# A change to a kernel

A Trainium2 kernel in raw Bass for eight cores. Each change is traced through the code before it is run; then its result is given, and at the end why.

## The inputs

From the reference program:

~~~python
D_MODEL = 1024
BATCH = 4
SEQ = 4096
DEPTH = 1
D_MIX = D_MODEL
W_A = D_MIX // 2
W_B = D_MIX - W_A
CHUNK = 128
HEADS_A = 8
DH_A = W_A // HEADS_A
SPATIAL_INIT_STD = 0.02
S5_GROUP = 16
S5_GROUPS = W_B // S5_GROUP
S5_STATE = 64
DT_MIN = 1e-3
DT_MAX = 1e-1
N_EXPERT_GROUPS = 4
EXPERTS_PER_GROUP = 8
TOP_K = 2
D_EXPERT = 256
PLE_DIM = 256
EPS = 1e-6
kernel_name = "hymba_gmlp_s5_hmoe_block"
def setup_inputs(seed: int = 0) -> dict:
    key = jax.random.key(seed)
    ks = iter(jax.random.split(key, 40))
    L, D = DEPTH, D_MODEL
    G, P, C = S5_GROUPS, S5_STATE, S5_GROUP
    NG, EPG, F = N_EXPERT_GROUPS, EXPERTS_PER_GROUP, D_EXPERT
    nrm = lambda shape, std: jax.random.normal(next(ks), shape, jnp.float32) * std
    gain = lambda shape: 1.0 + nrm(shape, 0.02)
    n_idx = jnp.arange(P, dtype=jnp.float32)
    return {
        "x": nrm((BATCH, SEQ, D), 1.0),
        "p": nrm((L, BATCH, SEQ, PLE_DIM), 1.0),
        "norm1": gain((L, D)),
        "w_in": nrm((L, D, 2 * W_A + W_B), D ** -0.5),
        "sgu_norm": gain((L, W_A)),
        "w_spatial": nrm((L, HEADS_A, CHUNK, CHUNK), SPATIAL_INIT_STD),
        "b_spatial": gain((L, HEADS_A, CHUNK)),
        "a_re": -0.5 + nrm((L, G, P), 0.01),
        "a_im": math.pi * n_idx[None, None, :] + nrm((L, G, P), 0.01),
        "log_dt": jax.random.uniform(next(ks), (L, G), jnp.float32, math.log(DT_MIN), math.log(DT_MAX)),
        "b_re": nrm((L, G, P, C), (2 * C) ** -0.5),
        "b_im": nrm((L, G, P, C), (2 * C) ** -0.5),
        "c_re": nrm((L, G, C, P), (2 * P) ** -0.5),
        "c_im": nrm((L, G, C, P), (2 * P) ** -0.5),
        "d_skip": nrm((L, W_B), 1.0),
        "w_glu": nrm((L, W_B, 2 * W_B), W_B ** -0.5),
        "b_glu": nrm((L, 2 * W_B), 0.02),
        "out_norm_a": gain((L, W_A)),
        "out_norm_b": gain((L, W_B)),
        "w_out": nrm((L, D_MIX, D), D_MIX ** -0.5),
        "norm2": gain((L, D)),
        "w_coarse": nrm((L, D, NG), D ** -0.5),
        "b_coarse": nrm((L, NG), 0.01),
        "w_fine": nrm((L, NG, D, EPG), D ** -0.5),
        "b_fine": nrm((L, NG, EPG), 0.01),
        "w_gate_e": nrm((L, NG, EPG, D, F), D ** -0.5),
        "w_up_e": nrm((L, NG, EPG, D, F), D ** -0.5),
        "w_down_e": nrm((L, NG, EPG, F, D), F ** -0.5),
        "norm3": gain((L, D)),
        "w_ple_gate": nrm((L, D, D), D ** -0.5),
        "w_ple_proj": nrm((L, PLE_DIM, D), PLE_DIM ** -0.5),
        "final_norm": gain((D,)),
    }
~~~

## The kernel

This version passes the check below. Parts that the changes do not touch are left out, as marked.

~~~python
import math
import numpy as np
import ml_dtypes
from contextlib import ExitStack
import concourse.bass as bass
import concourse.mybir as mybir
from concourse.bass_utils import run_bass_kernel_spmd
F32 = mybir.dt.float32
BF16 = mybir.dt.bfloat16
I32 = mybir.dt.int32
AF = mybir.ActivationFunctionType
ALU = mybir.AluOpType
SAME_ENG_WAIT = True
N_DMA_SEMS = 132
DMA_CLS = {"hw": (0, 12), "sw": (12, 8), "w0": (20, 8), "wl": (28, 8), "gat": (36, 8), "sct": (44, 8), "out": (52, 8), "xgat": (60, 2), "xsct": (62, 2), "xwl": (64, 2)}
# ... lines 16 to 20 left out
NB = 10
NBB = 7
NCOL = 152
NTAIL = 24
BASE = 16512
TOP = 229344
WSZ = 128 * 6144
# ... lines 28 to 30 left out
def _is_psum_key(k):
    if isinstance(k, tuple):
# ... lines 33 to 53 stand in the diff
        self.hi = hi
    def take(self, shape, dtype):
        n = 4 if dtype in (F32, I32) else 2
        for d in shape[1:]:
            n *= d
        off = self.cur
        self.cur = off + (n + 31) // 32 * 32
        assert self.cur <= self.hi, (shape, self.cur, self.hi)
        return off
class Prog:
    def __init__(self, nc):
        self.nc = nc
# ... lines 66 to 73 stand in the diff
        self.bounds = {}
        self.keep = set()
# ... lines 76 to 102 stand in the diff
        op.signal = False
        op.seq = 0
# ... lines 105 to 111 stand in the diff
            deps.update(s["pw"])
            if _is_psum_key(k):
# ... lines 114 to 127 left out
        for k in pwrites:
# ... lines 129 to 138 left out
            deps.update(s["pw"])
            deps.update(s["war"])
            s["w"].append(op.idx)
# ... lines 142 to 153 stand in the diff
            self.last[eng] = op.idx
        op.deps = deps
        self.ops.append(op)
        return op
    def barrier(self):
        deps = set(self.last.values()) | set(self.dmas_since_barrier)
        self.dmas_since_barrier = []
# ... lines 161 to 166 stand in the diff
        ops = self.ops
        def skip_same(dop, op):
            return dop.eng == op.eng and (not op.is_dma) and (dop.eng == "pe" or not SAME_ENG_WAIT)
        for op in ops:
            for d in op.deps:
                dop = ops[d]
# ... lines 173 to 187 stand in the diff
                need = {}
                for d in op.deps:
                    dop = ops[d]
                    if dop.is_dma:
                        key = ("d", dop.slot)
                        val = dop.target
                    else:
                        if skip_same(dop, op):
                            continue
                        key = ("e", dop.eng)
# ... lines 198 to 200 left out
                if op.is_dma:
                    key = ("d", op.slot)
# ... lines 203 to 205 left out
                for key, val in need.items():
                    if waited.get(key, 0) >= val:
                        continue
                    waited[key] = val
                    sem = dsem[key[1]] if key[0] == "d" else sems[key[1]]
# ... lines 211 to 214 left out
                if op.is_dma:
                    ins.then_inc(dsem[op.slot], 16)
# ... lines 217 to 228 left out
            while pos < len(st):
# ... lines 230 to 242 left out
                with eng.register(f"flag_{eng_name}_{blk}") as r:
# ... lines 244 to 249 left out
                    with eng.Else():
                        own = sum(1 for o in group if o.signal and not o.is_dma)
                        if own:
                            if seq0:
                                eng.wait_ge(sems[eng_name], seq0)
                            eng.sem_inc(sems[eng_name], own)
                        for k in sorted({o.slot for o in group if o.is_dma}):
                            if dma0.get(k, 0):
                                eng.wait_ge(dsem[k], dma0[k])
                            eng.sem_inc(dsem[k], 16 * sum(1 for o in group if o.is_dma and o.slot == k))
                waited.clear()
                waited.update(kept)
        with nc.Block() as block:
# ... lines 263 to 272 left out
            def _(e):
# ... lines 274 to 278 left out
            def _(e):
                run("sp", e)
        self.es.close()
    def _rw(self, out, ins, pw):
        reads = []
        for x in ins:
            if isinstance(x, V):
                reads.extend(x.keys)
        if pw:
# ... lines 288 to 306 stand in the diff
            kw["scale"] = self._a(scale)
        if bias is not None:
            kw["bias"] = self._a(bias)
        rw = self._rw(out, (a, scale, bias), pw)
        if accum is not None:
# ... lines 312 to 333 stand in the diff
        oap = self._a(out)
        iap = self._a(a)
# ... lines 336 to 342 stand in the diff
                                                        bounds_check=self.bounds[most], oob_is_err=False),
                 reads=list(table.keys) + list(idx.keys), writes=list(out.keys), is_dma=True, cls=cls)
    def scatter(self, table, idx, a, most, cls="sct"):
        self.add("pool", lambda e: e.indirect_dma_start(out=table.ap, out_offset=bass.IndirectOffsetOnAxis(ap=idx.ap, axis=0),
                                                        in_=a.ap, in_offset=None, bounds_check=self.bounds[most], oob_is_err=False),
                 reads=list(a.keys) + list(idx.keys), pwrites=list(table.keys), is_dma=True, cls=cls)
def pipeline(nt, stages, t0=0):
    ns = len(stages)
    for step in range(nt - t0 + ns - 1):
        for s_ in reversed(range(ns)):
            t = t0 + step - s_
# ... lines 354 to 360 stand in the diff
    din("x", [NTOK, 1024]); din("xprev", [NTOK, 1024]); din("p", [NTOK, 256])
    din("w_in", [1024, 1536]); din("w_glu", [512, 1024]); din("w_out", [1024, 1024])
# ... lines 363 to 374 left out
    yd = V(nc.dram_tensor("yd", [2 * NTOK, 1024], F32, kind="Internal").ap(), "yd")
    P.mem = Mem(BASE, TOP)
    ident = P.tile([128, 128], F32, "ident")
# ... lines 378 to 384 stand in the diff
    wts = P.tile([128, 2, 16], F32, "wts", es=es_t)
    gidx = P.tile([128, NCOL], I32, "gidx", es=es_t)
    sidx = P.tile([128, NCOL], I32, "sidx", es=es_t)
# ... lines 388 to 392 left out
    for e_ in range(NE):
        P.flags[("x", e_)] = fl[:, e_:e_ + 1]
        P.flags[("xa", e_)] = fl[:, e_:e_ + 1]
# ... lines 396 to 439 stand in the diff
            n *= d
        v = t[:, 0:n]
        if len(shape) == 3:
            return v.re("p (a b) -> p a b", a=shape[1])
        if len(shape) == 4:
            return v.re("p (a b c) -> p a b c", a=shape[1], b=shape[2])
# ... lines 446 to 456 stand in the diff
    kf = newt(); P.ts(kf, kf1, -MAGIC, ALU.add)
    LN2_HI = 0.693359375; LN2_LO = -2.12194440e-4
    r0 = newt(); P.stt(r0, kf, -LN2_HI, ldt, ALU.mult, ALU.add)
# ... lines 460 to 491 left out
    for _ in range(4):
# ... lines 493 to 505 left out
    Bbr = newt(S3); Bbi = newt(S3)
    cmul(Bbr, Bbi, kr.us(2).bc(S3), ki.us(2).bc(S3), bre, bim, S3)
    pwr = newt((128, 16, 8)); pwi = newt((128, 16, 8))
# ... lines 509 to 515 left out
    rvr = newt((128, 16, 8)); rvi = newt((128, 16, 8))
# ... lines 517 to 524 left out
    ivr = newt(); ivi = newt()
# ... lines 526 to 531 left out
    while n < NSEG:
        sh = (128, 16, n)
# ... lines 534 to 586 stand in the diff
    Xi2 = [P.tile([128, 16, NCH + 1], BF16, f"Xi{i}", es=es_a) for i in range(2)]
    xin_r = P.tile([128, 16], F32, "xin_r", es=es_a); xin_i = P.tile([128, 16], F32, "xin_i", es=es_a)
    P.add("dve", lambda e: e.memset(xin_r.ap, 0.0), writes=["xin_r"])
    P.add("dve", lambda e: e.memset(xin_i.ap, 0.0), writes=["xin_i"])
    ds2 = [P.tile([128, 8, 8, 16], BF16, f"ds_bf{i}", es=es_a) for i in range(2)]
# ... lines 592 to 608 stand in the diff
    psZ = [P.ptile([128, 512], F32, f"psZa{i}", es=es_ps) for i in range(2)]
    psA = P.ptile([128, 2, 512], F32, "psA", es=es_ps)
    psB = P.ptile([128, 2, 512], F32, "psB", es=es_ps)
# ... lines 612 to 616 left out
    def A_front(blk):
        main = blk >= 2
        src = I["x"] if main else I["xprev"]
# ... lines 620 to 653 left out
    def A_level1(blk, halves=(0, 1)):
        main = blk >= 2
        ub = Ub2[blk % 2]
        Xr = Xr2[blk % 2]; Xi = Xi2[blk % 2]
# ... lines 658 to 692 left out
    def A_out(blk, part):
        t0 = (blk % 2) * 1024
        zb = Zb2[blk % 2]; ub = Ub2[blk % 2]
        Xr = Xr2[blk % 2]; Xi = Xi2[blk % 2]
        yT = ub.re("p (ct j) c -> p ct j c", ct=4)
        if part == 0:
            for ct in range(4):
                def pY(hh, ct=ct):
                    return psZ[hh] if ct % 2 == 0 else (psAf if hh == 0 else psBf)[:, 0:512]
                ds_ = ds2[ct % 2]; yp_ = ypre2[ct % 2]
                for gl in range(8):
# ... lines 704 to 711 stand in the diff
                for hh in range(2):
                    yv = pY(hh).re("p (g j c) -> p g j c", g=4, j=8)
                    P.tt(ypv[:, hh * 4:(hh + 1) * 4], yv, ds_[:, hh * 4:(hh + 1) * 4], ALU.add, pw=True)
                P.actf(y_bf[:, :, ct * 128:(ct + 1) * 128], yp_, GELU, pw=True)
            return
        for ct in range(4):
            pq = psN_bank(ct % 2)
            for j in range(8):
                P.tr(pq[:, j * 128:(j + 1) * 128], y_bf[:, j, ct * 128:(ct + 1) * 128], identb)
# ... lines 721 to 754 left out
    A_out(2, 0)
    A_level1(3, halves=(1,))
# ... lines 757 to 765 stand in the diff
    Winu = Winuv[:, :, 0:512].rk("Winu"); Winv = Winuv[:, :, 512:1024].rk("Winv")
    P.dma(Winu, I["w_in"][:, 0:512].rearrange("(c p) f -> p c f", p=128), q="pool")
# ... lines 768 to 777 stand in the diff
    sgu_bc = P.tile([128, 512], F32, "sgu_bc", es=es_b)
    P.dma(sgu_bc, I["gvec"][5:6, 0:512].partition_broadcast(128).rearrange("p a n -> p (a n)"))
# ... lines 780 to 791 left out
    xsb = ring(2, [128, 1024], F32, "xsb"); xsb2 = ring(2, [128, 1024], F32, "xsc")
    hst = ring(2, [128, 1024], F32, "hst")
    xnbt = ring(2, [128, 1024], BF16, "xnbt"); xnTt = ring(2, [128, 8, 128], BF16, "xnTt")
    sqb = P.tile([128, 1024], BF16, "sqb", es=es_b)
    NS = 3
    ssb = [ring(NS, [128, 1], F32, f"ssb{j}_") for j in range(3)]
    stb = [ring(NS, [128, 1], F32, f"stb{j}_") for j in range(3)]
    srb = [ring(NS, [128, 1], F32, f"srb{j}_") for j in range(3)]
# ... lines 800 to 808 left out
    def hdr(t):
        return V(hd[t * 128:(t + 1) * 128, :], ("hd", t))
    def b_s0(t):
        P.dma(xsb[t % 2], I["x"][t * 128:(t + 1) * 128, :])
# ... lines 813 to 819 stand in the diff
        P.cp(xnTt[t % 2], psTt, eng="dve")
    def b_s2(t):
# ... lines 822 to 832 left out
        for hh in range(8):
# ... lines 834 to 846 left out
    def b_s7(t):
        cols = slice(t * 128, (t + 1) * 128)
        for hh in range(2):
            o = psD[:, hh * 512:(hh + 1) * 512]
            for kk in range(8):
                lhs = mTa[t % 2][:, kk, :] if kk < 4 else mixTb[:, kk - 4, cols]
                P.mm(o, lhs, Wout[:, kk, hh * 512:(hh + 1) * 512], kk == 0, kk == 7)
        P.tt(hst[t % 2], xsb2[t % 2], psD, ALU.add)
        P.dma(hdr(t), hst[t % 2])
# ... lines 856 to 867 stand in the diff
    cst = P.tile([128, 384], F32, "cst", es=es_n)
    P.dma(cst, I["cst"])
# ... lines 870 to 875 left out
    xfs = ringn(3, [128, 1024], F32, "xf")
# ... lines 877 to 886 left out
    def hk2(t):
        return hin[t % 4]
    def n_sg(t):
        P.dma(hin[t % 4], hdr(t))
        if t % 4 == 2 and NBB + t // 4 < NB:
            wload(NBB + t // 4)
    def n_s0(t):
# ... lines 894 to 900 stand in the diff
    def n_s2(t):
        for dc in range(8):
            P.tr(psH[t % 2][:, dc, :], xhi[t % 3][:, dc * 128:(dc + 1) * 128], identb)
# ... lines 904 to 908 left out
    def n_s3(t):
        terms = []
        for dc in range(8):
            terms += [(hiTt[t % 2][:, dc, :], wrh[:, dc, :]), (hiTt[t % 2][:, dc, :], wrl[:, dc, :]), (loTt[t % 2][:, dc, :], wrh[:, dc, :])]
        for n_, (l_, r_) in enumerate(terms):
# ... lines 914 to 920 stand in the diff
    def reduce_x(out, in_, op):
        P.add("dve", lambda e: e.tensor_reduce(out=out.ap, in_=in_.ap, axis=AXX, op=op),
              reads=list(in_.keys), writes=list(out.keys))
# ... lines 924 to 931 left out
    S4 = (128, 16, 4); S8 = (128, 16, 8)
# ... lines 933 to 990 left out
    slot = rt([128, 2, 16])
    for k, Mk in enumerate((M1, M2)):
        Mf = Mk.re("p t g e -> p t (g e)")
        P.tt(Mf, Mf, slots, ALU.mult)
        reduce_x(slot[:, k, :], Mf, ALU.add)
    ha = rt([128, 32]); P.ts(ha, slot.re("p k t -> p (k t)"), 1.0 / 128, ALU.mult, s2=-HB, op1=ALU.add)
# ... lines 997 to 1006 stand in the diff
            j = qd * 8 + jj
            P.ts(rh[:, jj, :], io152, hi_[:, j:j + 1], ALU.is_equal, s2=rowv[:, j:j + 1], op1=ALU.mult, pw=True)
# ... lines 1009 to 1012 left out
    row = rt([128, NCOL]); P.stt(row, psIdx[:, 0:NCOL], -1.0, emp, ALU.add, ALU.add)
    P.cp(sidx, row, eng="act")
    P.ts(emp, row, float(NTOK) - 0.5, ALU.is_gt, s2=-float(NTOK), op1=ALU.mult)
    P.tt(gidx, row, emp, ALU.add)
    P.barrier()
# ... lines 1018 to 1021 left out
    stg = ringm(3, [128, 2048], F32, "stg")
# ... lines 1023 to 1059 left out
        for hh in range(2):
# ... lines 1061 to 1066 left out
        P.blk = blk
        for c, col in enumerate(cols):
            P.gather(half(xgX, c), xnd, gidx[:, col:col + 1], NTOK - 1, cls=cls)
        P.blk = None
    def extra(cols, blk, k, scls):
        P.blk = blk
# ... lines 1073 to 1078 left out
        P.blk = None
# ... lines 1080 to 1094 left out
        e_, j = pieces[n]
        src = I["wall"][e_ * WSZ:(e_ + 1) * WSZ].rearrange("(p n) -> p n", p=128)[:, j * 2048:(j + 1) * 2048]
# ... lines 1097 to 1105 left out
    for _ in range(3):
# ... lines 1107 to 1131 left out
        for lag, fn_ in ((0, m_w), (5, m_g), (6, lambda e_: cast_point(3 * e_)), (6, m_d), (6, lambda e_: cast_point(3 * e_ + 1)), (3, m_t), (4, m_u), (6, lambda e_: cast_point(3 * e_ + 2))):
            if 0 <= st_ - lag < NE:
                fn_(st_ - lag)
    P.blk = "tail"
# ... lines 1136 to 1144 left out
    def tload(i):
        k = i % 2
        def fn(e):
            with e.register(f"tl{i}") as r:
# ... lines 1149 to 1152 left out
                got = e.get_value_cache().lookup(v * 4)
# ... lines 1154 to 1161 left out
        P.blk = "tail"
    P.blk = None
    P.keep = set()
    P.barrier()
    es_ps.close()
# ... lines 1167 to 1172 stand in the diff
        return [P.tile(shape, dt, f"{name}{i}", es=es_3) for i in range(n)]
    pst = ring3(3, [128, 256], F32, "ptst"); pbf = ring3(2, [128, 256], BF16, "pbf")
    xh3 = ring3(2, [128, 1024], BF16, "xh3"); x3T = ring3(2, [128, 8, 128], BF16, "x3T")
# ... lines 1176 to 1178 left out
    NS3 = 3
    ss3 = [ring3(NS3, [128, 1], F32, f"ss3{j}_") for j in range(2)]
    st3 = [ring3(NS3, [128, 1], F32, f"st3{j}_") for j in range(2)]
    sr3 = [ring3(NS3, [128, 1], F32, f"sr3{j}_") for j in range(2)]
# ... lines 1183 to 1187 left out
    def hk_(t):
        return hrow[t % NH]
# ... lines 1190 to 1195 left out
    def c_s0(t):
        for k in range(2):
            P.stt(hk_(t), ygs[k][t % 2], wts[:, k, t:t + 1], hk_(t), ALU.mult, ALU.add)
# ... lines 1199 to 1205 stand in the diff
        for kk in range(2):
            P.tr(pslot(t)[:, kk, :], pbf[t % 2][:, kk * 128:(kk + 1) * 128], identb)
# ... lines 1208 to 1214 left out
        for hh in range(2):
# ... lines 1216 to 1226 left out
        P.actf(sq3, hk_(t), AF.Square, accum=ss3[1][t % NS3])
# ... lines 1228 to 1232 left out
    P.barrier()
    es_ps.close()
    P.emit(final_wait_keys=["OUT"])
# ... lines 1236 to 1243 left out
    hm = np.zeros((128, 2), np.float32); hm[:64, 0] = 1; hm[64:, 1] = 1
# ... lines 1245 to 1305 left out
~~~

## The check

Each version is built for the chip and then run in the instruction-level simulator with its race detector on. The run must end, and the outputs must be finite and agree with the reference within bounds. A version can fail by a data race, a semaphore race, a deadlock, NaN or inf, wrong values, a read of memory that it has not written, or a refusal by the build. The simulator fills memory that was never written with NaN and refuses most reads of bytes that still belong to an earlier tile. The race detector takes semaphore waits and drains, with what follows from them, as order. Queue order serves between TensorE's matmuls and transposes, except in the row-tile case below; on another engine it does not order a compute instruction's write after an earlier compute instruction's read, whatever the distance. It also counts as data races, when nothing orders them, two engines on one PSUM bank and 32-partition quadrant, reads included; two matmuls from different row tiles of one tiling mode into one bank and quadrant; and two Pool instructions in which different Q7 cores both read or both write the same 16 partitions, the cores being counted from each operand's start partition. A wait on an engine's compute instruction covers its earlier compute instructions. Most reads of SBUF or PSUM bytes last written under another tensor's name are refused, padding included.

## Change 1, to the kernel above

~~~diff
--- before.py
+++ after.py
@@ -33,21 +33,31 @@
         k = k[0]
     return isinstance(k, str) and k.startswith("ps")
 class Op:
-    __slots__ = ("eng", "fn", "deps", "signal", "seq", "is_dma", "slot", "target", "idx", "blk")
+    __slots__ = ("eng", "fn", "deps", "signal", "seq", "is_dma", "slot", "target", "idx", "blk", "seg", "cls", "cost", "grp", "size")
+KEYT = {}
 class V:
-    def __init__(self, ap, keys):
+    def __init__(self, ap, keys, t=None):
         self.ap = ap
         self.keys = tuple(keys) if isinstance(keys, (list, tuple)) else (keys,)
+        self.t = t
     def __getitem__(self, idx):
-        return V(self.ap[idx], self.keys)
+        return V(self.ap[idx], self.keys, self.t)
     def rk(self, *keys):
-        return V(self.ap, keys)
+        if self.t is not None:
+            for k in keys:
+                assert KEYT.setdefault(k, self.t) == self.t, k
+        return V(self.ap, keys, self.t)
     def re(self, pattern, **kw):
-        return V(self.ap.rearrange(pattern, **kw), self.keys)
+        return V(self.ap.rearrange(pattern, **kw), self.keys, self.t)
     def bc(self, shape):
-        return V(self.ap.broadcast_to(list(shape)), self.keys)
+        return V(self.ap.broadcast_to(list(shape)), self.keys, self.t)
     def us(self, d):
-        return V(self.ap.unsqueeze(d), self.keys)
+        return V(self.ap.unsqueeze(d), self.keys, self.t)
+def _n(x):
+    n = 1
+    for d in x.ap.shape[1:]:
+        n *= d
+    return n
 class Mem:
     def __init__(self, lo, hi):
         self.cur = lo
@@ -66,8 +76,12 @@
         self.ops = []
         self.es = ExitStack()
         self.st = {}
-        self.dma_uses = [0] * N_DMA_SEMS
-        self.cls_n = {}
+        self.tiles = []
+        self.seg = 0
+        self.sched = set()
+        self.pbank = 0
+        self.grp = 0
+        self.mmg = 0
         self.mem = None
         self.blk = None
         self.flags = {}
@@ -76,27 +90,56 @@
         self.uid = 0
         self.last = {}
         self.dmas_since_barrier = []
-    def tile(self, shape, dtype, key=None, es=None):
+    def claim(self, key, lo, hi):
+        t = len(self.tiles)
+        inherit = set()
+        for old in self.tiles:
+            if old["lo"] < hi and lo < old["hi"]:
+                inherit |= old["ops"]
+                old["live"] = False
+        self.tiles.append({"lo": lo, "hi": hi, "ops": set(), "inherit": inherit, "live": True, "key": key})
+        assert key not in KEYT, key
+        KEYT[key] = t
+        return t
+    def tile(self, shape, dtype, key=None, es=None, track=True):
         self.uid += 1
         name = f"t{self.uid}"
-        t = self.nc.alloc_sbuf_tensor_at(name, list(shape), dtype, offset=(es or self.mem).take(shape, dtype))
-        return V(t[:], key or name)
+        off = (es or self.mem).take(shape, dtype)
+        n = 4 if dtype in (F32, I32) else 2
+        for d in shape[1:]:
+            n *= d
+        t = self.nc.alloc_sbuf_tensor_at(name, list(shape), dtype, offset=off)
+        key = key or name
+        return V(t[:], key, self.claim(key, off, off + n) if track else None)
     def ptile(self, shape, dtype, key=None, es=None):
         self.uid += 1
         name = f"p{self.uid}"
-        t = (es or self.es).enter_context(self.nc.psum_tensor(name, list(shape), dtype))
-        return V(t[:], key or name)
+        n = 4 if dtype in (F32, I32) else 2
+        for d in shape[1:]:
+            n *= d
+        es = es or self.es
+        t = es.enter_context(self.nc.psum_tensor(name, list(shape), dtype))
+        at = self.pbank
+        self.pbank += (n + 2047) // 2048
+        def back():
+            self.pbank = at
+        es.callback(back)
+        key = key or name
+        lo = (1 << 24) + at * 2048
+        return V(t[:], key, self.claim(key, lo, lo + (n + 2047) // 2048 * 2048))
     def _s(self, k):
         s = self.st.get(k)
         if s is None:
             s = self.st[k] = {"w": [], "r": [], "war": [], "pw": [], "pr": [], "blk": None}
+            if k in KEYT:
+                s["war"] = list(self.tiles[KEYT[k]]["inherit"])
         if self.blk != s["blk"]:
             if self.blk is not None:
                 s["pw"] = list(set(s["pw"] + s["w"]))
                 s["pr"] = list(set(s["pr"] + s["r"] + s["war"]))
             s["blk"] = self.blk
         return s
-    def add(self, eng, fn, reads=(), writes=(), pwrites=(), is_dma=False, extra_deps=(), cls=None):
+    def add(self, eng, fn, reads=(), writes=(), pwrites=(), is_dma=False, extra_deps=(), cls=None, cost=None, grp=None, size=0):
         op = Op()
         op.eng = eng
         op.fn = fn
@@ -105,7 +148,19 @@
         op.is_dma = is_dma
         op.idx = len(self.ops)
         op.blk = self.blk
+        op.seg = self.seg
+        op.cost = cost if cost is not None else {"pe": 100, "act": 500, "dve": 200, "pool": 500, "sp": 300}[eng]
+        op.size = size
+        if grp is None:
+            self.grp += 1
+            grp = self.grp
+        op.grp = grp
         deps = set(extra_deps)
+        for k in tuple(reads) + tuple(writes) + tuple(pwrites):
+            if k in KEYT:
+                tl = self.tiles[KEYT[k]]
+                assert tl["live"], k
+                tl["ops"].add(op.idx)
         for k in reads:
             s = self._s(k)
             deps.update(s["w"])
@@ -142,12 +197,7 @@
         deps.discard(op.idx)
         if is_dma:
             cls = cls or ("sw" if eng == "pool" else "hw")
-            base, cnt = DMA_CLS[cls]
-            k = self.cls_n.get(cls, 0)
-            self.cls_n[cls] = k + 1
-            op.slot = base + k % cnt
-            self.dma_uses[op.slot] += 1
-            op.target = 16 * self.dma_uses[op.slot]
+            op.cls = cls
             if cls != "w0":
                 self.dmas_since_barrier.append(op.idx)
         elif fn is not None:
@@ -161,6 +211,87 @@
         for e in ("pe", "act", "dve", "pool", "sp"):
             self.add(e, None, extra_deps=deps)
         self.st = {k: v for k, v in self.st.items() if k in self.keep}
+        for tl in self.tiles:
+            tl["ops"] = set()
+            tl["inherit"] = set()
+        self.seg += 1
+    def arrange(self, ops):
+        own = {op.idx: op for op in ops}
+        units = {}
+        for op in ops:
+            units.setdefault((op.eng, op.grp), []).append(op)
+        uid = {}
+        ulist = []
+        for u in units.values():
+            for op in u:
+                uid[op.idx] = len(ulist)
+            ulist.append(u)
+        nu = len(ulist)
+        preds = [set() for _ in range(nu)]
+        succs = [set() for _ in range(nu)]
+        for op in ops:
+            for d in op.deps:
+                if d in own and uid[d] != uid[op.idx]:
+                    preds[uid[op.idx]].add(uid[d])
+                    succs[uid[d]].add(uid[op.idx])
+        cost = [sum(op.cost for op in u) for u in ulist]
+        eng = [u[0].eng for u in ulist]
+        dma = [u[0].is_dma for u in ulist]
+        full = [cost[i] + (2000 + ulist[i][0].size // 250 if dma[i] else 0) for i in range(nu)]
+        order = sorted(range(nu), key=lambda i: ulist[i][0].idx)
+        tail = [0] * nu
+        left = [len(x) for x in succs]
+        stack = [i for i in range(nu) if left[i] == 0]
+        while stack:
+            i = stack.pop()
+            tail[i] = full[i] + max([tail[j] + (60 if eng[j] == eng[i] else 180) for j in succs[i]], default=0)
+            for p in preds[i]:
+                left[p] -= 1
+                if left[p] == 0:
+                    stack.append(p)
+        wait = [len(x) for x in preds]
+        est = [0] * nu
+        avail = {}
+        for i in order:
+            if wait[i] == 0:
+                avail.setdefault(eng[i], []).append(i)
+        free = {}
+        dma_free = 0
+        out = []
+        done = 0
+        while done < nu:
+            best = None
+            for e, lst in avail.items():
+                if not lst:
+                    continue
+                f = free.get(e, 0)
+                t = max(f, min(est[i] for i in lst))
+                if best is None or t < best[0]:
+                    best = (t, e)
+            t, e = best
+            lst = avail[e]
+            pick = max((i for i in lst if est[i] <= t + 40), key=lambda i: (tail[i], -ulist[i][0].idx))
+            lst.remove(pick)
+            start = max(t, est[pick])
+            free[e] = start + cost[pick]
+            end = free[e]
+            if dma[pick]:
+                sz = ulist[pick][0].size
+                b = max(end, dma_free)
+                dma_free = b + sz // 300
+                end = dma_free + 2000
+            out.append((start, done, pick))
+            done += 1
+            for j in succs[pick]:
+                lag = 0 if eng[j] == "pe" and e == "pe" else (60 if eng[j] == e and not dma[pick] else 180)
+                est[j] = max(est[j], end + lag)
+                wait[j] -= 1
+                if wait[j] == 0:
+                    avail.setdefault(eng[j], []).append(j)
+        streams = {}
+        for _, _, i in out:
+            streams.setdefault(eng[i], []).extend(ulist[i])
+        return streams
     def emit(self, final_wait_keys=()):
         nc = self.nc
         self.add("sp", None, reads=final_wait_keys)
@@ -173,15 +304,35 @@
                 if dop.is_dma or skip_same(dop, op):
                     continue
                 dop.signal = True
-        cnt = {}
-        for op in ops:
-            if op.signal and not op.is_dma:
-                cnt[op.eng] = cnt.get(op.eng, 0) + 1
-                op.seq = cnt[op.eng]
         engs = ["pe", "act", "dve", "pool", "sp"]
+        streams = {e: [] for e in engs}
+        for seg in range(self.seg + 1):
+            part = [op for op in ops if op.seg == seg]
+            got = {e: [op for op in part if op.eng == e] for e in engs}
+            if seg in self.sched:
+                head = [op for op in part if op.fn is None]
+                got = self.arrange([op for op in part if op.fn is not None])
+                for e in engs:
+                    got[e] = got.get(e, []) + [op for op in head if op.eng == e]
+            for e in engs:
+                streams[e].extend(got[e])
+        cls_n = {}
+        dma_uses = [0] * N_DMA_SEMS
+        for e in engs:
+            n = 0
+            for op in streams[e]:
+                if op.is_dma:
+                    base, c = DMA_CLS[op.cls]
+                    k = cls_n.get(op.cls, 0)
+                    cls_n[op.cls] = k + 1
+                    op.slot = base + k % c
+                    dma_uses[op.slot] += 1
+                    op.target = 16 * dma_uses[op.slot]
+                elif op.signal:
+                    n += 1
+                    op.seq = n
         sems = {e: self.es.enter_context(nc.semaphore(f"sem_{e}")) for e in engs}
         dsem = [self.es.enter_context(nc.semaphore(f"dsem{i}")) for i in range(N_DMA_SEMS)]
-        streams = {e: [op for op in ops if op.eng == e] for e in engs}
         def run(eng_name, eng):
             waited = {}
             def one(op):
@@ -288,19 +439,26 @@
             return dict(reads=reads, pwrites=list(out.keys))
         return dict(reads=reads, writes=list(out.keys))
     @staticmethod
+    def _c(eng, n, k):
+        if eng == "dve":
+            return int(65 + max(110, k * n))
+        if eng == "act":
+            return int(210 + 0.83 * n)
+        return int(150 + 2.0 * n) if n > 1 else 450
+    @staticmethod
     def _a(x):
         return x.ap if isinstance(x, V) else x
     def tt(self, out, a, b, op, eng="dve", pw=False):
-        self.add(eng, lambda e: e.tensor_tensor(out=out.ap, in0=a.ap, in1=b.ap, op=op), **self._rw(out, (a, b), pw))
+        self.add(eng, lambda e: e.tensor_tensor(out=out.ap, in0=a.ap, in1=b.ap, op=op), cost=self._c(eng, _n(out), 1.14), **self._rw(out, (a, b), pw))
     def ts(self, out, a, s1, op0, s2=None, op1=None, eng="dve", pw=False):
         kw = {}
         if op1 is not None:
             kw["op1"] = op1
         self.add(eng, lambda e: e.tensor_scalar(out=out.ap, in0=a.ap, scalar1=self._a(s1), scalar2=self._a(s2), op0=op0, **kw),
-                 **self._rw(out, (a, s1, s2), pw))
+                 cost=self._c(eng, _n(out), 0.6) if eng == "dve" else 250, **self._rw(out, (a, s1, s2), pw))
     def stt(self, out, a, s, b, op0, op1, pw=False):
         self.add("dve", lambda e: e.scalar_tensor_tensor(out=out.ap, in0=a.ap, scalar=self._a(s), in1=b.ap, op0=op0, op1=op1),
-                 **self._rw(out, (a, s, b), pw))
+                 cost=self._c("dve", _n(out), 1.2), **self._rw(out, (a, s, b), pw))
     def actf(self, out, a, func, scale=None, bias=None, accum=None, pw=False):
         kw = {}
         if scale is not None:
@@ -312,22 +470,25 @@
             kw["accum_out"] = accum.ap
             rw.setdefault("writes", [])
             rw["writes"] = list(rw["writes"]) + list(accum.keys)
-        self.add("act", lambda e: e.activation(out=out.ap, in_=a.ap, func=func, **kw), **rw)
+        self.add("act", lambda e: e.activation(out=out.ap, in_=a.ap, func=func, **kw), cost=self._c("act", _n(out), 1) + (190 if accum is not None else 0), **rw)
     def cp(self, out, a, eng="dve", pw=False):
         if eng == "act":
-            self.add("act", lambda e: e.copy(out=out.ap, in_=a.ap), **self._rw(out, (a,), pw))
+            self.add("act", lambda e: e.copy(out=out.ap, in_=a.ap), cost=self._c("act", _n(out), 1), **self._rw(out, (a,), pw))
         else:
-            self.add(eng, lambda e: e.tensor_copy(out=out.ap, in_=a.ap), **self._rw(out, (a,), pw))
+            self.add(eng, lambda e: e.tensor_copy(out=out.ap, in_=a.ap), cost=self._c(eng, _n(out), 0.8), **self._rw(out, (a,), pw))
     def mm(self, out, lhsT, rhs, start, stop):
+        if start:
+            self.grp += 1
+            self.mmg = self.grp
         self.add("pe", lambda e: e.matmul(out.ap, lhsT=lhsT.ap, rhs=rhs.ap, start=start, stop=stop),
-                 reads=list(lhsT.keys) + list(rhs.keys), pwrites=list(out.keys))
+                 reads=list(lhsT.keys) + list(rhs.keys), pwrites=list(out.keys), grp=self.mmg, cost=30 + int(0.42 * _n(rhs)))
     def tr(self, out, a, ident):
         self.add("pe", lambda e: e.transpose(out=out.ap, in_=a.ap, identity=ident.ap),
-                 reads=list(a.keys) + list(ident.keys), pwrites=list(out.keys))
+                 reads=list(a.keys) + list(ident.keys), pwrites=list(out.keys), cost=85)
     def scan(self, out, d0, d1, init):
         self.add("dve", lambda e: e.tensor_tensor_scan(out=out.ap, data0=d0.ap, data1=d1.ap, initial=self._a(init),
                                                         op0=ALU.mult, op1=ALU.add),
-                 **self._rw(out, (d0, d1, init), True))
+                 cost=int(65 + 4.1 * _n(out)), **self._rw(out, (d0, d1, init), True))
     def recip(self, out, a):
         self.add("dve", lambda e: e.reciprocal(out=out.ap, in_=a.ap), **self._rw(out, (a,), False))
     def dma(self, out, a, q="sp", pw=False, cls=None, **kw):
@@ -336,7 +497,10 @@
         rd = list(a.keys) if isinstance(a, V) else []
         wk = list(out.keys) if isinstance(out, V) else ["OUT"]
         which = dict(pwrites=wk) if (pw or not isinstance(out, V)) else dict(writes=wk)
-        self.add(q, lambda e: e.dma_start(out=oap, in_=iap, **kw), reads=rd, is_dma=True, cls=cls, **which)
+        size = 4
+        for d in oap.shape:
+            size *= d
+        self.add(q, lambda e: e.dma_start(out=oap, in_=iap, **kw), reads=rd, is_dma=True, cls=cls, size=size, cost=(1000 if q == "pool" else 400), **which)
     def gather(self, out, table, idx, most, cls="gat"):
         self.add("pool", lambda e: e.indirect_dma_start(out=out.ap, out_offset=None, in_=table.ap,
                                                         in_offset=bass.IndirectOffsetOnAxis(ap=idx.ap, axis=0),
@@ -354,7 +518,9 @@
             if t0 <= t < nt:
                 stages[s_](t)
 def build_program(nc):
+    KEYT.clear()
     P = Prog(nc)
+    P.sched = {0, 2}
     I = {}
     def din(name, shape, dt=F32):
         I[name] = nc.dram_tensor(name, list(shape), dt, kind="ExternalInput").ap()
@@ -378,7 +544,8 @@
     identb = P.tile([128, 128], BF16, "identb")
     P.dma(ident, I["ident"])
     P.cp(identb, ident)
-    gbc = P.tile([128, 1024], F32, "gbc")
+    GOFF = P.mem.cur
+    gbc = [P.tile([128, 1024], F32, "gbc")]
     mixTb = P.tile([128, 4, NTOK], BF16, "mixTb", es=Mem(TOP - 16384, TOP))
     HLO = P.mem.cur + 32
     es_t = Mem(HLO, TOP)
@@ -396,44 +563,44 @@
     P.flags["tail"] = tfl
     wrf = P.tile([128, 8, 36], F32, "wrf", es=es_t)
     HEND = es_t.cur
-    def load_gain(row, n=1024, col0=0):
-        P.dma(gbc[:, 0:n], I["gvec"][row:row + 1, col0:col0 + n].partition_broadcast(128).rearrange("p a n -> p (a n)"))
+    def load_gain(row):
+        gbc[0] = P.tile([128, 1024], F32, f"gbc_{row}", es=Mem(GOFF, TOP))
+        P.dma(gbc[0], I["gvec"][row:row + 1, :].partition_broadcast(128).rearrange("p a n -> p (a n)"))
     nhalf = P.tile([128, 1], F32, "nhalf")
     P.add("dve", lambda e: e.memset(nhalf.ap, -0.5), writes=["nhalf"])
     def rstd_from_ss(ss, n, tmp, out):
         P.ts(tmp, ss, 1.0 / n, ALU.mult, s2=EPS, op1=ALU.add, eng="pool")
         P.tt(out, tmp, nhalf, ALU.pow, eng="pool")
-    def norm_tm(src, dst_bf, scratch, ss, tmp, rstd, lo_bf=None, xf=None):
-        P.actf(scratch, src, AF.Square, accum=ss)
-        rstd_from_ss(ss, 1024, tmp, rstd)
-        if lo_bf is None:
-            P.stt(dst_bf, src, rstd, gbc, ALU.mult, ALU.mult)
-        else:
-            P.stt(xf, src, rstd, gbc, ALU.mult, ALU.mult)
-            P.cp(dst_bf, xf, eng="act")
-            P.tt(lo_bf, xf, dst_bf, ALU.subtract)
-    es_a = Mem(HLO, TOP - 16384)
+    es_a = Mem(HEND, TOP - 16384)
     sm = lambda shape, key=None, dt=F32: P.tile(shape, dt, key, es=es_a)
     NSEG = 64
     NCH = 128
     rho = P.tile([128, 16], F32, "rho", es=es_a)
     Rr = P.tile([128, 16, NSEG], F32, "Rr", es=es_a); Ri = P.tile([128, 16, NSEG], F32, "Ri", es=es_a)
-    QTp = P.tile([128, 32, 2, 128], BF16, "QTp", es=es_a)
+    QT = P.tile([128, 16, 2, 128], BF16, "QT", es=es_a)
     MT = P.tile([128, 32, 128], BF16, "MT", es=es_a)
     PT = P.tile([128, 16, 2, 128], BF16, "PT", es=es_a)
     Wins = P.tile([128, 8, 512], BF16, "Wins", es=es_a)
     P.dma(Wins, I["w_in"][:, 1024:1536].rearrange("(c p) f -> p c f", p=128), q="pool")
     gT1 = P.tile([128, 8], F32, "gT1", es=es_a); P.dma(gT1, I["gT"])
+    Ub2 = [P.tile([128, 32, 128], BF16, f"Ub{i}", es=es_a) for i in range(2)]
+    Zb2 = [P.tile([128, 32, 8, 16], BF16, f"Zb{i}", es=es_a) for i in range(2)]
+    xT_blk = P.tile([128, 8, 1024], BF16, "xTblk", es=es_a)
+    xst = [P.tile([128, 1024], F32, f"xst{i}", es=es_a) for i in range(2)]
+    xnb = [P.tile([128, 1024], BF16, f"xnb{i}", es=es_a) for i in range(4)]
+    sq_scr = P.tile([128, 1024], BF16, "sq_scr", es=es_a)
+    sst = [P.tile([128, 1], F32, f"ss{i}", es=es_a) for i in range(2)]
+    stmp = [P.tile([128, 1], F32, f"stmp{i}", es=es_a) for i in range(2)]
+    srs = [P.tile([128, 1], F32, f"srs{i}", es=es_a) for i in range(2)]
     es_s = Mem(es_a.cur, es_a.hi)
     sm = lambda shape, key=None, dt=F32: P.tile(shape, dt, key, es=es_s)
-    hmask = sm([128, 2], "hmask"); P.dma(hmask, I["hmask"])
     are = sm([128, 16]); aim = sm([128, 16]); ldt = sm([128, 16])
     P.dma(are, I["are"]); P.dma(aim, I["aim"]); P.dma(ldt, I["ldt"])
     bre = sm([128, 16, 16]); bim = sm([128, 16, 16]); cre = sm([128, 16, 16]); cim = sm([128, 16, 16])
     for t, n in ((bre, "bre"), (bim, "bim"), (cre, "cre"), (cim, "cim")):
         P.dma(t.re("p a b -> p (a b)"), I[n])
     maskM = sm([128, 128]); P.dma(maskM, I["maskM"])
-    ctmp = [sm([128, 2048]) for _ in range(4)]
+    ctmp = [sm([128, 1024]) for _ in range(4)]
     def view(t, shape):
         n = 1
         for d in shape[1:]:
@@ -446,11 +613,15 @@
         return v
     def newt(shape=(128, 16)):
         return sm(list(shape))
-    def cmul(orr, oi, ar, ai, br_, bi_, shape):
+    def cmul(orr, oi, ar, ai, br_, bi_, shape, neg=False):
         t1, t2, t3, t4 = [view(t, shape) for t in ctmp]
         P.tt(t1, ar, br_, ALU.mult); P.tt(t2, ai, bi_, ALU.mult)
         P.tt(t3, ar, bi_, ALU.mult); P.tt(t4, ai, br_, ALU.mult)
-        P.tt(orr, t1, t2, ALU.subtract, pw=True); P.tt(oi, t3, t4, ALU.add, pw=True)
+        P.tt(orr, t1, t2, ALU.subtract, pw=True)
+        if neg:
+            P.stt(oi, t3, -1.0, t4, ALU.mult, ALU.subtract, pw=True)
+        else:
+            P.tt(oi, t3, t4, ALU.add, pw=True)
     MAGIC = 12582912.0
     kf0 = newt(); P.ts(kf0, ldt, 1.0 / math.log(2.0), ALU.mult)
     kf1 = newt(); P.ts(kf1, kf0, MAGIC, ALU.add)
@@ -534,53 +705,46 @@
         cmul(Rr[:, :, n:2 * n], Ri[:, :, n:2 * n], Rr[:, :, 0:n], Ri[:, :, 0:n],
              Rr[:, :, n - 1:n].bc(sh), Ri[:, :, n - 1:n].bc(sh), sh)
         n *= 2
-    S4 = (128, 16, 8, 16)
-    PNr = newt(S4); PNi = newt(S4)
-    cmul(PNr, PNi, rvr.us(3).bc(S4), rvi.us(3).bc(S4), Bbr.us(2).bc(S4), Bbi.us(2).bc(S4), S4)
-    QNr = newt(S4); QNi = newt(S4)
-    cmul(QNr, QNi, pwr.us(3).bc(S4), pwi.us(3).bc(S4), cre.us(2).bc(S4), cim.us(2).bc(S4), S4)
-    QMr = newt(S4); QMi = newt(S4)
-    cmul(QMr, QMi, QNr, QNi, ivr.us(2).us(3).bc(S4), ivi.us(2).us(3).bc(S4), S4)
-    QMp = newt((128, 32, 2, 128))
-    QTv = QTp.re("p (gp h) r c -> p gp h r c", h=2)
-    QMv = QMp.re("p (gp h) r c -> p gp h r c", h=2)
-    for h in range(2):
-        hm = hmask[:, h:h + 1]
-        P.ts(QTv[:, :, h, 0, :], QNr.re("p g j c -> p g (j c)"), hm, ALU.mult, pw=True)
-        P.ts(QTv[:, :, h, 1, :], QNi.re("p g j c -> p g (j c)"), hm, ALU.mult, s2=-1.0, op1=ALU.mult, pw=True)
-        P.ts(QMv[:, :, h, 0, :], QMr.re("p g j c -> p g (j c)"), hm, ALU.mult, pw=True)
-        P.ts(QMv[:, :, h, 1, :], QMi.re("p g j c -> p g (j c)"), hm, ALU.mult, s2=-1.0, op1=ALU.mult, pw=True)
-    with ExitStack() as es_sp:
-        ps_m = [P.ptile([128, 4, 128], F32, f"ps_m{i}", es=es_sp) for i in range(2)]
-        ps_t = [P.ptile([128, 4, 128], F32, f"ps_t{i}", es=es_sp) for i in range(2)]
-        for q4 in range(8):
+    S4 = (128, 8, 8, 16)
+    PN = [newt(S4) for _ in range(2)]
+    QN = [newt(S4) for _ in range(2)]
+    QM = [newt(S4) for _ in range(2)]
+    es_sp = ExitStack()
+    ps_m = [P.ptile([128, 4, 128], F32, f"ps_m{i}", es=es_sp) for i in range(2)]
+    ps_t = [P.ptile([128, 4, 128], F32, f"ps_t{i}", es=es_sp) for i in range(2)]
+    for part in range(2):
+        gs = slice(part * 8, part * 8 + 8)
+        cmul(PN[0], PN[1], rvr[:, gs].us(3).bc(S4), rvi[:, gs].us(3).bc(S4), Bbr[:, gs].us(2).bc(S4), Bbi[:, gs].us(2).bc(S4), S4)
+        cmul(QN[0], QN[1], pwr[:, gs].us(3).bc(S4), pwi[:, gs].us(3).bc(S4), cre[:, gs].us(2).bc(S4), cim[:, gs].us(2).bc(S4), S4)
+        cmul(QM[0], QM[1], QN[0], QN[1], ivr[:, gs].us(2).us(3).bc(S4), ivi[:, gs].us(2).us(3).bc(S4), S4, neg=True)
+        P.cp(QT[:, gs, 0, :], QN[0].re("p g j c -> p g (j c)"), eng="act", pw=True)
+        P.actf(QT[:, gs, 1, :], QN[1].re("p g j c -> p g (j c)"), AF.Copy, scale=-1.0, pw=True)
+        for q4 in range(4):
             pm = ps_m[q4 % 2]
             for k_ in range(4):
-                g = q4 * 4 + k_
-                gp = g // 2
-                P.mm(pm[:, k_, :], PNr[:, gp].re("p i c -> p (i c)"), QMp[:, g, 0, :], True, False)
-                P.mm(pm[:, k_, :], PNi[:, gp].re("p i c -> p (i c)"), QMp[:, g, 1, :], False, True)
-            P.tt(MT[:, q4 * 4:(q4 + 1) * 4, :], pm, maskM.us(1).bc((128, 4, 128)), ALU.mult, pw=True)
-        for q2 in range(8):
+                gp = q4 * 2 + k_ // 2
+                hp = slice(64 * (k_ % 2), 64 * (k_ % 2) + 64)
+                for ri in range(2):
+                    P.mm(pm[:, k_, :], PN[ri][hp, gp].re("p i c -> p (i c)"), QM[ri][hp, gp].re("p j c -> p (j c)"), ri == 0, ri == 1)
+            g0 = part * 16 + q4 * 4
+            P.tt(MT[:, g0:g0 + 4, :], pm, maskM.us(1).bc((128, 4, 128)), ALU.mult, pw=True)
+        for q2 in range(4):
             pt_ = ps_t[q2 % 2]
             for k_ in range(2):
-                gp = q2 * 2 + k_
-                for ri, pn in ((0, PNr), (1, PNi)):
-                    P.tr(pt_[:, 2 * k_ + ri, :], pn[:, gp].re("p i c -> p (i c)"), ident)
-            P.cp(PT[:, q2 * 2:(q2 + 1) * 2].re("p a b c -> p (a b) c"), pt_, eng="act", pw=True)
-        P.barrier()
-    P.barrier()
+                for ri in range(2):
+                    P.tr(pt_[:, 2 * k_ + ri, :], PN[ri][:, q2 * 2 + k_].re("p i c -> p (i c)"), ident)
+            gp0 = part * 8 + q2 * 2
+            P.cp(PT[:, gp0:gp0 + 2].re("p a b c -> p (a b) c"), pt_, eng="act", pw=True)
+    es_sp.close()
     Wglu = P.tile([128, 4, 1024], BF16, "Wglu", es=es_a)
+    dg_bc = P.tile([128, 1024], F32, "dg_bc", es=es_a)
     P.dma(Wglu, I["w_glu"].rearrange("(c p) f -> p c f", p=128), q="pool")
     bglu_bc = P.tile([128, 1024], F32, "bglu_bc", es=es_a)
     P.dma(bglu_bc, I["bglu"].partition_broadcast(128).rearrange("p a n -> p (a n)"))
-    dsk_bc = gbc[:, 0:512].rk("gbcA")
+    dsk_bc = dg_bc[:, 0:512].rk("dsk")
     P.dma(dsk_bc, I["gvec"][5:6, 512:1024].partition_broadcast(128).rearrange("p a n -> p (a n)"))
-    gob_bc = gbc[:, 512:1024].rk("gbcB")
+    gob_bc = dg_bc[:, 512:1024].rk("gob")
     P.dma(gob_bc, I["gvec"][4:5, 512:1024].partition_broadcast(128).rearrange("p a n -> p (a n)"))
-    xT_blk = P.tile([128, 8, 1024], BF16, "xTblk", es=es_a)
-    Zb2 = [P.tile([128, 32, 8, 16], BF16, f"Zb{i}", es=es_a) for i in range(2)]
-    Ub2 = [P.tile([128, 32, 128], BF16, f"Ub{i}", es=es_a) for i in range(2)]
     T1 = P.tile([128, 8, NSEG], F32, "T1", es=es_a); T2 = P.tile([128, 8, NSEG], F32, "T2", es=es_a)
     TA = P.tile([128, 8, NSEG], F32, "TA", es=es_a); TB = P.tile([128, 8, NSEG], F32, "TB", es=es_a)
     Xr2 = [P.tile([128, 16, NCH + 1], BF16, f"Xr{i}", es=es_a) for i in range(2)]
@@ -592,17 +756,11 @@
     ypre2 = [P.tile([128, 8, 128], F32, f"ypre{i}", es=es_a) for i in range(2)]
     y_bf = P.tile([128, 8, 512], BF16, "y_bf", es=es_a)
     obn = y_bf
-    xst = [P.tile([128, 1024], F32, f"xst{i}", es=es_a) for i in range(2)]
-    xnb = [P.tile([128, 1024], BF16, f"xnb{i}", es=es_a) for i in range(4)]
-    sq_scr = P.tile([128, 1024], BF16, "sq_scr", es=es_a)
     gas = [P.tile([128, 512], F32, f"ga{i}", es=es_a) for i in range(3)]
     gss = [P.tile([128, 512], F32, f"gs{i}", es=es_a) for i in range(3)]
     sst3 = [P.tile([128, 1], F32, f"ssg{i}", es=es_a) for i in range(3)]
-    stmp3 = [P.tile([128, 1], F32, f"stg{i}", es=es_a) for i in range(3)]
+    stmp3 = [P.tile([128, 1], F32, f"sgB{i}", es=es_a) for i in range(3)]
     srs3 = [P.tile([128, 1], F32, f"srg{i}", es=es_a) for i in range(3)]
-    sst = [P.tile([128, 1], F32, f"ss{i}", es=es_a) for i in range(2)]
-    stmp = [P.tile([128, 1], F32, f"stmp{i}", es=es_a) for i in range(2)]
-    srs = [P.tile([128, 1], F32, f"srs{i}", es=es_a) for i in range(2)]
     cr1 = P.tile([128, 8], F32, "cr1", es=es_a); cr2 = P.tile([128, 8], F32, "cr2", es=es_a)
     es_ps = ExitStack()
     psN = P.ptile([128, 4, 512], BF16, "psN", es=es_ps)
@@ -704,8 +862,9 @@
                     g = ct * 8 + gl
                     gp = g // 2
                     o = pY(gl // 4)[:, (gl % 4) * 128:(gl % 4 + 1) * 128]
-                    P.mm(o, Xr[:, gp, 0:NCH], QTp[:, g, 0, :], True, False)
-                    P.mm(o, Xi[:, gp, 0:NCH], QTp[:, g, 1, :], False, False)
+                    hp = slice(64 * (g % 2), 64 * (g % 2) + 64)
+                    P.mm(o, Xr[hp, gp, 0:NCH], QT[hp, gp, 0, :], True, False)
+                    P.mm(o, Xi[hp, gp, 0:NCH], QT[hp, gp, 1, :], False, False)
                     P.mm(o, ub[:, g, :], MT[:, g, :], False, True)
                 P.tt(ds_, zb[:, ct * 8:(ct + 1) * 8], dsk_bc[:, ct * 128:(ct + 1) * 128].re("p (g c) -> p g c", g=8).us(2).bc((128, 8, 8, 16)), ALU.mult, eng="pool")
                 ypv = yp_.re("p j (g c) -> p g j c", g=8)
@@ -757,9 +916,9 @@
     A_out(2, 1)
     A_out(3, 0)
     A_out(3, 1)
-    P.barrier()
     es_ps.close()
     load_gain(0)
+    gain1 = gbc[0]
     P.dma(wrf, I["wr"].rearrange("(c p) f -> p c f", p=128))
     es_b = Mem(HEND + NBB * 12288, TOP - 16384)
     Winuv = P.tile([128, 8, 1024], BF16, "Winuv", es=es_b)
@@ -768,10 +927,11 @@
     P.dma(Winv, I["w_in"][:, 512:1024].rearrange("(c p) f -> p c f", p=128), q="pool")
     Wout = P.tile([128, 8, 1024], BF16, "Wout", es=es_b)
     P.dma(Wout, I["w_out"].rearrange("(c p) f -> p c f", p=128), q="pool")
-    wring = P.tile([128, NB * 6144], BF16, "wring", es=Mem(HEND, TOP))
+    wring = P.tile([128, NB * 6144], BF16, "wring", es=Mem(HEND, TOP), track=False)
     P.keep = {("W", k) for k in range(NB)}
     def wload(e_):
-        k = e_ % NB
+        k = e_
+        P.claim(("W", k), HEND + k * 12288, HEND + (k + 1) * 12288)
         P.dma(wring[:, k * 6144:(k + 1) * 6144].rk(("W", k)), I["wall"][e_ * WSZ:(e_ + 1) * WSZ].rearrange("(p n) -> p n", p=128),
               q="pool", cls="w0", max_dma_last_dim=8192)
     bsp = P.tile([128, 512], F32, "bsp", es=es_b); P.dma(bsp, I["bsp"])
@@ -813,7 +973,7 @@
         P.actf(sqb, xsb[t % 2], AF.Square, accum=ssb[0][t % NS])
         rstd3(0, t, 1024)
     def b_s1(t):
-        P.stt(xnbt[t % 2], xsb[t % 2], srb[0][t % NS], gbc, ALU.mult, ALU.mult)
+        P.stt(xnbt[t % 2], xsb[t % 2], srb[0][t % NS], gain1, ALU.mult, ALU.mult)
         for dc in range(8):
             P.tr(psTt[:, dc, :], xnbt[t % 2][:, dc * 128:(dc + 1) * 128], identb)
     def b_s1b(t):
@@ -856,12 +1016,12 @@
         if t % 2 == 0 and t // 2 < NBB:
             wload(t // 2)
     pipeline(16, [b_s0, b_s1, b_s1b, b_s2, b_s3, b_s4, b_s5, b_s6, b_s6b, b_s7])
-    P.barrier()
     es_ps.close()
     RLO = HEND + NB * 12288
     es_m = Mem(RLO, TOP)
     ring = wring
     load_gain(1)
+    gain2 = gbc[0]
     es_n = Mem(RLO, TOP)
     br_bc = P.tile([128, 36], F32, "br_bc", es=es_n)
     P.dma(br_bc, I["br"].partition_broadcast(128).rearrange("p a n -> p (a n)"))
@@ -894,7 +1054,7 @@
         P.actf(sq2, hk2(t), AF.Square, accum=ss2[t % 3])
         rstd_from_ss(ss2[t % 3], 1024, st2[t % 3], sr2[t % 3])
     def n_s1(t):
-        P.stt(xfs[t % 3], hk2(t), sr2[t % 3], gbc, ALU.mult, ALU.mult)
+        P.stt(xfs[t % 3], hk2(t), sr2[t % 3], gain2, ALU.mult, ALU.mult)
         P.cp(xhi[t % 3], xfs[t % 3], eng="act")
         P.dma(V(xnd.ap[t * 128:(t + 1) * 128, :], "xnd"), xhi[t % 3], pw=True)
         P.tt(xlo[t % 2], xfs[t % 3], xhi[t % 3], ALU.subtract)
@@ -914,7 +1074,6 @@
             P.mm(psLG[t % 2][:, 0:36], l_, r_, n_ == 0, n_ == len(terms) - 1)
         P.tt(logit[:, t, :], psLG[t % 2][:, 0:36], br_bc, ALU.add, pw=True)
     pipeline(16, [n_sg, lambda t: None, n_s0, n_s1, n_s2, n_s2b, n_s3])
-    P.barrier()
     es_ps.close()
     rt = lambda shape, dt=F32: P.tile(shape, dt, None, es=es_r)
     AXX = mybir.AxisListType.X
@@ -997,10 +1156,10 @@
     hb = rt([128, 32]); P.ts(hb, ha, MAGIC2, ALU.add)
     hi_ = rt([128, 32]); P.ts(hi_, hb, -MAGIC2, ALU.add)
     lo_ = rt([128, 32]); P.stt(lo_, hi_, -128.0, slot.re("p k t -> p (k t)"), ALU.mult, ALU.add)
-    OHlo = [rt([128, 8, 128]) for _ in range(2)]
-    RH = [rt([128, 8, NCOL]) for _ in range(2)]
+    OHlo = [rt([128, 8, 128]) for _ in range(4)]
+    RH = [rt([128, 8, NCOL]) for _ in range(4)]
     for qd in range(4):
-        ol, rh = OHlo[qd % 2], RH[qd % 2]
+        ol, rh = OHlo[qd], RH[qd]
         sh = (128, 8, 128)
         P.tt(ol, lo_[:, qd * 8:(qd + 1) * 8].us(2).bc(sh), io128.us(1).bc(sh), ALU.is_equal)
         for jj in range(8):
@@ -1167,6 +1326,7 @@
     es_3 = Mem(HEND + 45056, TOP)
     NH = 9
     load_gain(2)
+    gain3 = gbc[0]
     gbc2 = P.tile([128, 1024], F32, "gbc2", es=es_3)
     P.dma(gbc2, I["gvec"][3:4, :].partition_broadcast(128).rearrange("p a n -> p (a n)"))
     def ring3(n, shape, dt, name):
@@ -1199,7 +1359,7 @@
         P.actf(sq3, hk_(t), AF.Square, accum=ss3[0][t % NS3])
         rstd_from_ss(ss3[0][t % NS3], 1024, st3[0][t % NS3], sr3[0][t % NS3])
     def c_s1(t):
-        P.stt(xh3[t % 2], hk_(t), sr3[0][t % NS3], gbc, ALU.mult, ALU.mult)
+        P.stt(xh3[t % 2], hk_(t), sr3[0][t % NS3], gain3, ALU.mult, ALU.mult)
         P.cp(pbf[t % 2], pst[t % 3], eng="act")
         for dc in range(8):
             P.tr(psT3[t % 2][:, dc, :], xh3[t % 2][:, dc * 128:(dc + 1) * 128], identb)
~~~

### Trace

1. Hunks in order.
- `Op`, `V`, `KEYT`, `_n`: a view carries its tile number; `rk` registers keys.
- `claim`, `tile`, `ptile`, `_s`: a new tile inherits the ops of overlapped tiles as `war`; PSUM addresses are modelled by `pbank`.
- `add`: cost, `grp`, `seg`, `assert tl["live"]`; DMA slot choice leaves `add`.
- `barrier`, `arrange`, `emit`: segments 0 and 2 are list-scheduled; `seq`, `slot` and `target` follow stream order.
- Cost arguments; `mm` groups from `start`.
- `gbc` becomes one tile per gain at `GOFF`; `norm_tm` removed.
- `es_a` starts at `HEND`; `QTp` becomes `QT` [128,16,2,128]; front tiles move ahead of `es_s`; `hmask` removed; `ctmp` halved; `cmul(neg)`.
- Setup in two parts; matmuls into `ps_m` take `hp` partition halves; two barriers removed.
- `dg_bc`; key `stg` renamed `sgB`; `A_out` matmuls into `psZ`/`psAf`/`psBf` take `hp`.
- Three more barriers removed; `wload` claims `("W", k)`; `gain1..3`; `OHlo`/`RH` four deep.

2. Segments. Five barriers go: two after setup, one after `A_out(3, 1)`, one after the `b_s0` pipeline and one after the `n_sg` pipeline. The first printed barrier left follows `P.tt(gidx, ...)`, so segment 0 spans setup, phases A, B, N and routing. By the printed barriers, segment 1 is the expert loop with its blocks and segment 2 the final phase. The waits lost are the all-engine joins before memory reuse; `claim` has to replace them.

3. Does `claim` cover reuse? `es_s = Mem(es_a.cur, es_a.hi)`, and `Wglu` onward is taken from `es_a.cur`, over the setup tiles. `inherit |= old["ops"]` runs over every overlapping tile, dead ones included, and `_s` puts the set in `war`. The `pwrites` branch prints `deps.update(s["war"])`; the `writes` branch is left out. `dsk`, `gob`, `Winu` register through `rk` and inherit at first use. `load_gain(0)` claims `gbc_0` over the unused `gbc`; `gbc_1` inherits the `b_s1` reads. `wload` runs for k = 0..6 in `b_s7` (t = 0,2,..,12) and 7,8,9 in `n_sg` (t = 2,6,10); each key is claimed once, and W7..W9 at `HEND + 7*12288` inherit the `es_b` ops. Whether `m_w` also calls `wload` is left out. PSUM: `ps_m0,1` and `ps_t0,1` are 4·128·4 = 2048 bytes, model banks 0..3; `es_sp.close()` returns `pbank` to 0; `psN` (4096 bytes) takes banks 0,1 and inherits. That the model matches the allocator is not shown.

4. Semaphores. `seq` is counted along each final stream, so `wait_ge` values stay monotone. Classes `hw` and `sw` each come from one queue in the printed code; the lines under `if op.is_dma: key = ("d", op.slot)` that guard slot reuse are left out. `out` is a topological order of units, and an `mm` group has no foreign op between its members in the printed loops, so no printed cycle arises.

5. Values of the new setup. `neg=True` gives `(t3 * -1) - t4`, the negated imaginary part that `QMv[..., 1, :]` held. The old matmul contracted over 128 partitions with half masked by `hmask` (`hm[:64, 0] = 1; hm[64:, 1] = 1`). New: `g0 + k_`, with `gp = q4*2 + k_//2` local and h = `k_ % 2`; part 1, q4 = 3, k_ = 3 gives g = 31, global gp = 15, h = 1. `PN` is 8·8·16 = 1024 fp32, equal to `ctmp`; the largest `Rr` step is 16·32 = 512. `QT[:, gs]` is written by ACT in both parts under key `QT` before `A_out` reads it. The arithmetic agrees.

6. Operands of the setup matmuls. `lhsT = PN[ri][hp, gp]` and `rhs = QM[ri][hp, gp]` are [64,128] fp32, both starting at partition 0 or both at 64. The Trainium skill, "TensorE: Matmul & The Clock Gate", states that the tile's row position follows the start partition of `lhsT`/`rhs`, at 0/32/64/96. The operands are legal: row tile 0 for even `k_`, row tile 64 for odd `k_`, both with K = 64, M = 128, one tiling mode.

7. Where do they write? part 0, q4 = 0, `pm = ps_m[0]`, one bank:
- k_ = 0: rows 0..63, `pm[:, 0, :]`, bytes 0..511, partitions 0..127, ri = 0 (start), ri = 1 (stop).
- k_ = 1: rows 64..127, bytes 512..1023, same bank, all four quadrants.
- k_ = 2: rows 0..63, bytes 1024..1535. k_ = 3: rows 64..127, bytes 1536..2047.
The same pattern repeats up to part 1, q4 = 3 on `ps_m[1]`. The Trainium skill, "PSUM — Partial Sum Buffer", states that different row tiles may not access one bank at the same time, that software has to synchronise them, and that disjoint columns do not help. The check counts this pair as a race and withholds queue order across row tiles.

8. Is there a wait between the row tiles? `mm` adds `pwrites=list(out.keys)` on key `ps_m0`. Any dependency between two such ops is PE to PE, and `skip_same` returns true for `dop.eng == op.eng and (not op.is_dma) and dop.eng == "pe"`. The signal loop skips it, and `one` does `if skip_same(dop, op): continue`. No `then_inc` and `wait_ge` pair joins them.

9. Could order arrive through another engine? A chain would need an op on another engine that depends on the k_ = 0 matmuls and precedes k_ = 1. The only reader of `pm` is `P.tt(MT[...], pm, ...)`, added after all four groups, so it depends on all eight matmuls. All four groups wait on the same producers, the `cmul` writes of `PN` and `QM`, and the part 1 rewrites wait for every part 0 reader. `arrange` may permute the four groups or place transposes into `ps_t` between them. A wait on such an op concerns `ps_t`; it could cover an earlier matmul only by accident of the schedule, and would have to do so for each row-tile switch in eight bank fills. The printed code provides no such wait, and the pair stands unordered.

10. `A_out`. ct = 0: g = 0..3 write `pY(0) = psZ[0]`, columns 0..511; `hp` alternates 0, 64, 0, 64, each followed by a full K = 128 matmul. Groups g = 0 and g = 1 again put row tiles 0 and 64 into one bank with no wait between them. The interleaved full-array matmul gives queue order at most. This is a second instance of the same fault, later than step 7 since it needs `MT`, which comes from `ps_m`. Accumulation flags hold because `grp=self.mmg` keeps each triple contiguous.

11. Remaining. Space in `es_a` (base raised to `HEND`, `QT` −8 KiB, `dg_bc` +4 KiB) and `es_r` (+2·4096 +2·4864 = 17920 bytes) cannot be totalled from the printed lines. `assert tl["live"]` and duplicate-key asserts on keys in omitted lines cannot be traced.

12. Weighing. A build assertion on space, liveness or keys would come first, but rests on unseen lines. The first fault that the printed lines show is steps 7 to 9: matmuls from row tiles 0 and 64 into one `ps_m` bank with no semaphore between them, early in segment 0. A stale-tile read through a mismatch of `pbank` or `inherit` is possible only. The expected result is a data race report on the `ps_m` bank.

Verdict before the run: it fails with a data race (chance of passing: 6 in 100).

### Result

The version failed with a data race.

~~~text
PsumBankConflict: PSUM bank conflict (core 0): PE WRITE(p160) and the earlier PE WRITE(p160) both use PSUM bank 0, partitions 0-31, and nothing orders them: the earlier instruction is PE instruction #18 and engine PE is only synchronized with PE instructions through #8. PSUM collision: two Tensor Engine matmuls from different row tiles (stationary operands at SBUF partitions 0 and 64, tiling mode 64x128) write the same PSUM bank quadrant (partitions 0-127 and 0-127) without ordering. The PE array runs different row tiles of one tiling mode concurrently; on trn2 this is NRT error 1004 (PSUM_COLLISION) at 4 or more fp32 columns per matmul and silently wrong sums at 1-2 columns.
Prior Instruction I-477 :  PE Matmult out=[dt.float32@p160_set:[[512, 128], [1, 128]]] in=[dt.float32@t159_201_set:[[1024, 64], [1, 128]], dt.float32@t155_197_set:[[1024, 64], [1, 128]]] start_tensor_calc=False stop_tensor_calc=True tile_size=(64, 128) tile_position=(0, 0)  update:S[sem_pe]++1
Current Instruction I-478 :  PE Matmult out=[dt.float32@p160_set+128:[[512, 128], [1, 128]]] in=[dt.float32@t158_200_set+65536:[[1024, 64], [1, 128]], dt.float32@t154_196_set+65536:[[1024, 64], [1, 128]]] start_tensor_calc=True stop_tensor_calc=False tile_size=(64, 128) tile_position=(64, 0)  update:S[sem_pe]++1
~~~

## Trying a fix

Steps 6 to 9 found it: I-477 is the stopping matmul of k_ = 0 at tile_position (0, 0), I-478 the starting one of k_ = 1 at (64, 0), offset 128, both in p160, `ps_m[0]`. Step 10 names the same slip in `A_out`; both places are mended.

~~~diff
--- before.py
+++ after.py
@@ -723,10 +723,10 @@
             pm = ps_m[q4 % 2]
             for k_ in range(4):
-                gp = q4 * 2 + k_ // 2
-                hp = slice(64 * (k_ % 2), 64 * (k_ % 2) + 64)
+                gp = q4 // 2 * 4 + k_
+                hp = slice(64 * (q4 % 2), 64 * (q4 % 2) + 64)
                 for ri in range(2):
                     P.mm(pm[:, k_, :], PN[ri][hp, gp].re("p i c -> p (i c)"), QM[ri][hp, gp].re("p j c -> p (j c)"), ri == 0, ri == 1)
-            g0 = part * 16 + q4 * 4
-            P.tt(MT[:, g0:g0 + 4, :], pm, maskM.us(1).bc((128, 4, 128)), ALU.mult, pw=True)
+            g0 = part * 8 + q4 // 2 * 4
+            P.tt(MT.re("p (g h) c -> p h g c", h=2)[:, q4 % 2, g0:g0 + 4, :], pm, maskM.us(1).bc((128, 4, 128)), ALU.mult, pw=True)
         for q2 in range(4):
             pt_ = ps_t[q2 % 2]
@@ -862,5 +862,5 @@
                     g = ct * 8 + gl
                     gp = g // 2
-                    o = pY(gl // 4)[:, (gl % 4) * 128:(gl % 4 + 1) * 128]
+                    o = pY(gl % 2)[:, (gl // 2) * 128:(gl // 2 + 1) * 128]
                     hp = slice(64 * (g % 2), 64 * (g % 2) + 64)
                     P.mm(o, Xr[hp, gp, 0:NCH], QT[hp, gp, 0, :], True, False)
@@ -868,8 +868,9 @@
                     P.mm(o, ub[:, g, :], MT[:, g, :], False, True)
                 P.tt(ds_, zb[:, ct * 8:(ct + 1) * 8], dsk_bc[:, ct * 128:(ct + 1) * 128].re("p (g c) -> p g c", g=8).us(2).bc((128, 8, 8, 16)), ALU.mult, eng="pool")
-                ypv = yp_.re("p j (g c) -> p g j c", g=8)
+                ypv = yp_.re("p j (g h c) -> p h g j c", g=4, h=2)
+                dsv = ds_.re("p (g h) j c -> p h g j c", h=2)
                 for hh in range(2):
                     yv = pY(hh).re("p (g j c) -> p g j c", g=4, j=8)
-                    P.tt(ypv[:, hh * 4:(hh + 1) * 4], yv, ds_[:, hh * 4:(hh + 1) * 4], ALU.add, pw=True)
+                    P.tt(ypv[:, hh], yv, dsv[:, hh], ALU.add, pw=True)
                 P.actf(y_bf[:, :, ct * 128:(ct + 1) * 128], yp_, GELU, pw=True)
             return
~~~

Each bank now takes one row tile: `ps_m[0]`, `psZ[0]` and `psA` rows 0 to 63, `ps_m[1]`, `psZ[1]` and `psB` rows 64 to 127. The strided views put g = 2·gp + h back in place, with no extra space or instruction. Full K = 128 matmuls in these banks are another tiling mode, left to queue order. The larger risk is a fault hidden so far in memory reuse or in the reordered streams of segments 0 and 2. Chance of passing: 57 in 100.

The patched version passed the check.

The run reports neither bank filling, of which only the `ps_m` one had been reported before; the patched version was not run on a chip. The patch cures the fault by giving each 64-row tile its own bank. It adds no wait and gives up no part of the change. The `A_out` hunks were not tested alone, so a fault there is not proven. That `psAf` and `psBf` are views of `psA` and `psB` rests on left-out lines.

## Why change 1 failed

The Trainium skill, "PSUM — Partial Sum Buffer", gives the rule that decides the case: matmuls from different row tiles of one tiling mode must not write one bank and quadrant unsynchronised, even at disjoint columns. The original kernel also filled one bank with four groups and skipped PE-to-PE waits, but its masked operands spanned all 128 rows, so queue order served. The fault is not one of the simulator alone: at 128 fp32 columns the skill gives error 1004 on the chip.

The trace in hindsight. The forecast of a data race was right, and steps 7 to 9 decided it; they hold. The message bears out step 9: PE was synchronized through #8 only, the earlier matmul being #18.

The build succeeded, which settles step 11's doubts on space, `live` and duplicate keys. The patched version keeps `claim` and `arrange` and passes, which clears steps 3 and 4 for the simulator; both rested partly on left-out lines, as did the segment numbering of step 2. The `A_out` fault claimed in step 10 was never tested in a run, and whether the full-array matmul between the row tiles orders them stays open; the patched version regroups those banks by `gl % 2`.

To carry over. When a change narrows a matmul's operands to some of the partitions, so that they fall into row tiles starting at 0, 32, 64 or 96, list which PSUM bank each row tile writes. Different row tiles of one tiling mode that share a bank and quadrant need an order from a wait or a drain, direct or through another engine, or else banks of their own; a builder that skips PE-to-PE waits supplies no direct one.
